# A change to a kernel

A Trainium2 kernel in raw Bass. Each change is traced through the code before it is run; then its result is given, and at the end why.

## The inputs

From the reference program:

~~~python
D_MODEL = 1024
BATCH = 1
SEQ = 512
DEPTH = 2
N_MIXERS = 4
HEAD_DIM = 64
ROPE_THETA = 500000.0
ROT_DIM = HEAD_DIM // 4
Q_BLOCK = 128
A_HEADS = 16
A_KV_HEADS = 4
A_WINDOW = 128
B_HEADS = 16
B_Q_RANK = 384
B_KV_RANK = 256
B_NOPE = 64
B_ROPE = 32
B_V = 64
C_HEADS = 16
C_KV_HEADS = 4
C_CMP_LEN = 32
C_CMP_STRIDE = 16
C_CMP_HIDDEN = 128
C_SEL_LEN = 64
C_N_SEL = 16
C_WINDOW = 512
D_HEADS = 8
D_SUB = 64
M_GROUPS = 4
M_PER_GROUP = 8
M_EXPERTS = M_GROUPS * M_PER_GROUP
M_TOPK = 2
M_HIDDEN = 512
LN_EPS = 1e-5
RMS_EPS = 1e-6
D_MIX = D_MODEL
N_GROUPS = 4
GROUP_WIDTH = D_MIX // N_GROUPS
N_HEADS_GROUP = GROUP_WIDTH // HEAD_DIM
CONF_KERNEL = 31
SHORT_KERNEL = 3
FFN_KERNEL = 3
D_FF = 2816
BLOCK_Q = 128
RET_CHUNK = 128
ROPE_BASE = 10000.0
NORM_EPS = 1e-6
N_IN_SLICES = 12
D_IN = N_IN_SLICES * GROUP_WIDTH
_drawn_inputs = setup_inputs
def setup_inputs(seed=0):
    out = dict(first_inputs(seed))
    for name, value in second_inputs(seed + 1).items():
        if name != "x":
            out[name + "_2"] = value
    return out
def setup_inputs(seed=0):
    import zlib
    import numpy as np
    out = dict(_drawn_inputs(seed))
    spreads = {}
    factors = {'b_q_norm': 7.01, 'b_kv_norm': 3.987, 'conf_dw_b_2': 2.848, 'conf_ln_b_2': 5.999}
    for name, (base, spread) in spreads.items():
        noise = np.random.default_rng([zlib.crc32(name.encode()), seed]).standard_normal(out[name].shape)
        drawn = base * np.exp(spread * noise) if base else spread * noise
        out[name] = jnp.asarray(drawn.astype(out[name].dtype))
    for name, factor in factors.items():
        out[name] = (out[name] * factor).astype(out[name].dtype)
    return out
~~~

## The kernel

This version passes the check below. Parts that the changes do not touch are left out, as marked.

~~~python
import math
from contextlib import ExitStack
import numpy as np
import concourse.bass as bass
from concourse import mybir
F32, BF16, I32, U32 = mybir.dt.float32, mybir.dt.bfloat16, mybir.dt.int32, mybir.dt.uint32
F32R = mybir.dt.float32r
ALU = mybir.AluOpType
ACT = mybir.ActivationFunctionType
AX = mybir.AxisListType
P = 128
SEQ = 512
D = 1024
NT = SEQ // P
ND = D // P
HD = 64
# ... lines 17 to 24 left out
SLOTS = 64
BELOW, WHOLE_PART = 63.0 / 128.0, 1.5 * 2.0 ** 23
MAX_BLOCKS = EXPERTS + SEQ * TOPK // SLOTS
COLS = MAX_BLOCKS + 2
MORE_COLS = COLS - (EXPERTS - 1)
# ... lines 30 to 32 left out
NO_ROW = 4096
# ... lines 34 to 44 left out
C_ICOL = C_I32 + 32
C_ISLOT = C_ICOL + COLS
C_TOK = C_ISLOT + P
C_HALF = C_TOK + NT
C_MASKA = C_HALF + 1
C_MASKS = C_MASKA + 2 * P
C_END = C_MASKS + P
# ... lines 52 to 66 left out
def constants():
# ... lines 68 to 73 left out
    c[:, C_BLK:C_BLK + P] = (i[:, None] // HD == i[None, :] // HD) / float(HD)
# ... lines 75 to 78 left out
    c[:, C_ICOL:C_ICOL + COLS] = np.arange(COLS)
    c[:, C_ISLOT:C_ISLOT + P] = i % SLOTS
    c[:, C_TOK:C_TOK + NT] = i[:, None] + P * np.arange(NT)
    c[:, C_HALF] = NO_ROW + i // SLOTS
# ... lines 83 to 116 left out
    eng.sem_inc(tick, 1)
class Core:
    def __init__(self, nc, a, out):
        self.nc, self.a, self.out, self.stale = nc, a, out, []
        self.resid = nc.alloc_sbuf_tensor("resid", [P, NT, D], F32)
        self.cst = nc.alloc_sbuf_tensor("cst", [P, C_END], F32)
        self.identb = nc.alloc_sbuf_tensor("identb", [P, P], BF16)
        self.maskab = nc.alloc_sbuf_tensor("maskab", [P, 2 * P], BF16)
        self.masksb = nc.alloc_sbuf_tensor("masksb", [P, P], BF16)
        self.rankb = nc.alloc_sbuf_tensor("rankb", [P, 2, P], BF16)
        self.ps = nc.alloc_psum_tensor("ps", [P, 8, 512], F32)
    def attention_buffers(self, st):
        self.hT, self.ring = st.sb("hT", [P, ND, SEQ]), st.sb("ring", [P, 6, 2048])
    def clear_stale(self, eng):
        for st in self.stale:
            for s in st.sems:
                eng.sem_clear(s)
    @property
    def early(self):
        return self.hT[:, :, :].rearrange("p (n a) s -> p n (a s)", n=2)
    def sweep(self, loads, work, products):
        sems = [s for st in self.stale for s in st.sems]
        half = -(-len(sems) // 2)
        with self.nc.Block(no_gpsimd_drain=True) as block:
            @block.sync
            def _(sp):
                loads(sp)
            @block.scalar
            def _(act):
                work(act)
            @block.tensor
            def _(pe):
                products(pe)
            @block.gpsimd
            def _(pool):
                for s in sems[:half]:
                    pool.sem_clear(s)
            @block.vector
            def _(dve):
                for s in sems[half:]:
                    dve.sem_clear(s)
        self.free_stale()
    def free_stale(self):
        for st in self.stale:
            st.sem_ctx.close()
        self.stale = []
    def run_on(self, pe, n):
        for _ in range(n):
            pe.matmul(self.ps[:, 6, :], self.ident, self.cst[:, 0:512], start=True, stop=True)
    def const(self, at, n=P):
        return self.cst[:, at:at + n]
    @property
    def ident(self):
        return self.const(C_ID)
def rope_tile(k, dve, link, raw, rot, tables, tmp, rotated):
    link(dve.tensor_tensor(tmp[:, 0, :], raw, tables[:, 0, :], ALU.mult))
    dve.wait_ge(*rotated)
    link(dve.tensor_tensor(tmp[:, 1, :], rot, tables[:, 1, :], ALU.mult))
class Split:
    def __init__(self, st, name, shape):
        self.hi, self.lo = st.sb(name + "_hi", shape, F32R), st.sb(name + "_lo", shape, F32R)
def split_matmul(pe, out, stationary, moving, first, last):
    pe.matmul(out, stationary[0], moving[0], start=first, stop=False)
    pe.matmul(out, stationary[0], moving[1], start=False, stop=False)
    return pe.matmul(out, stationary[1], moving[0], start=False, stop=last)
class Plan:
    def __init__(self, k, name, at):
        self.nc, self.name, self.at = k.nc, name, at
    def put(self, name, kb, shape, dt=F32):
        end = int(kb * 1024) + math.prod(shape[1:]) * (2 if dt == BF16 else 4)
        assert int(kb * 1024) % 32 == 0 and self.at + end <= self.nc.sbuf_usable_end, (name, self.at + end)
        return self.nc.alloc_sbuf_tensor_at(f"{self.name}_{name}", shape, dt, offset=self.at + int(kb * 1024))
    def split(self, name, hi_kb, lo_kb, shape):
        return self.put(name + "_hi", hi_kb, shape, F32R), self.put(name + "_lo", lo_kb, shape, F32R)
    def row(self, kb, tensors):
        out, at = [], int(kb * 1024)
        for name, shape, dt in tensors:
            out.append(self.put(name, at / 1024, shape, dt))
            at += -(-math.prod(shape[1:]) * (2 if dt == BF16 else 4) // 32) * 32
        return out
# ... lines 197 to 204 stand in the diff
        self.xs = plan.put("xs", xs_kb, [SLOTS, D])
        f, u, b = F32, U32, BF16
        self.w, = plan.row(first_kb, [("rw", [P, ND, NL], f)])
        (self.gl, self.gm, self.gi, self.ge, self.gs, self.gw, self.gf, self.ohg, self.picked, self.el, self.em, self.ei,
         self.ratio, self.den, self.ef, self.oh, self.oht, self.nb, self.ends, self.rank_f, self.blk_f, self.slot_f, self.base_f, self.val,
         self.tok, self.exp_f) = plan.row(then_kb, [
            ("gl", [P, NT, 8], f), ("gm", [P, NT, 8], f), ("gi", [P, NT, 8], u),
            ("ge", [P, NT, GROUPS], f), ("gs", [P, NT], f), ("gw", [P, NT], f), ("gf", [P, NT], f), ("ohg", [P, NT, GROUPS], f),
            ("picked", [P, NT, PER_GROUP, GROUPS], f), ("el", [P, NT, PER_GROUP], f), ("em", [P, NT, 8], f), ("ei", [P, NT, 8], u),
# ... lines 214 to 248 stand in the diff
        act.wait_ge(self.shifted, 1)
        act.activation(self.ge[:, :, :], self.ge[:, :, :], ACT.Exp).then_inc(self.expd, 1)
        act.wait_ge(self.ratioed, 1)
        act.activation(self.ratio[:, :], self.ratio[:, :], ACT.Exp).then_inc(self.expd, 1)
    def choose(self, k, dve, link, r):
        x = self
        lg = k.ps[:, 0, :].rearrange("p (t c) -> p t c", t=NT)
        link(dve.memset(x.gl[:, :, :], NEG))
        link(dve.memset(x.start[:, 0:1], float(EXPERTS)))
        dve.wait_ge(x.made, NT)
        link(dve.tensor_copy(x.gl[:, :, 0:GROUPS], lg[:, :, 0:GROUPS]))
        link(each(dve.max(x.gm[:, t, :], x.gl[:, t, :]) for t in range(NT)))
        link(each(dve.max_index(x.gi[:, t, :], x.gm[:, t, :], x.gl[:, t, :]) for t in range(NT)))
        dve.tensor_tensor(x.ge[:, :, :], x.gl[:, :, 0:GROUPS], x.gm[:, :, 0:1].to_broadcast([P, NT, GROUPS]), ALU.subtract).then_inc(x.shifted, 1)
        link(dve.tensor_copy(x.gf[:, :], x.gi[:, :, 0]))
        link(dve.tensor_tensor(x.ohg[:, :, :], k.cst[:, C_I32:C_I32 + GROUPS].unsqueeze(1).to_broadcast([P, NT, GROUPS]),
                               x.gf[:, :].unsqueeze(2).to_broadcast([P, NT, GROUPS]), ALU.is_equal))
        link(each(dve.tensor_tensor(x.picked[:, t], lg[:, t, GROUPS:NL].rearrange("p (g e) -> p e g", g=GROUPS),
                                    x.ohg[:, t, :].unsqueeze(1).to_broadcast([P, PER_GROUP, GROUPS]), ALU.mult) for t in range(NT)))
        link(dve.tensor_reduce(x.el[:, :, :], x.picked[:, :, :, :], AX.X, ALU.add))
        link(each(dve.max(x.em[:, t, :], x.el[:, t, :]) for t in range(NT)))
        link(each(dve.max_index(x.ei[:, t, :], x.em[:, t, :], x.el[:, t, :]) for t in range(NT)))
        dve.tensor_tensor(x.ratio[:, :], x.em[:, :, 1], x.em[:, :, 0], ALU.subtract).then_inc(x.ratioed, 1)
        link(dve.tensor_copy(x.ef[:, :, :], x.ei[:, :, 0:TOPK].rearrange("p t c -> p c t")))
        link(dve.scalar_tensor_tensor(x.ef[:, :, :], x.gf[:, :].unsqueeze(1).to_broadcast([P, TOPK, NT]), float(PER_GROUP), x.ef[:, :, :], ALU.mult, ALU.add))
        link(dve.tensor_tensor(x.oht[:, :, :], k.const(C_I32, 32).unsqueeze(1).to_broadcast([P, 8, EXPERTS]),
                               x.ef[:, :, :].rearrange("p c t -> p (c t)").unsqueeze(2).to_broadcast([P, 8, EXPERTS]), ALU.is_equal))
        dve.tensor_copy(x.oh[:, :, :], x.oht[:, :, :]).then_inc(x.chosen, 1)
        link(each(dve.tensor_scalar(x.tok[:, 4 * c:4 * c + 4], k.const(C_TOK, NT), k.cst[:, C_TOK:C_TOK + 1], float(-NO_ROW), ALU.subtract, ALU.add)
                  for c in range(TOPK)))
        link(each(dve.tensor_scalar(x.val[:, 4 * c:4 * c + 4], x.tok[:, 4 * c:4 * c + 4], 2.0, float(NO_ROW + 2 * SEQ * c), ALU.mult, ALU.add)
                  for c in range(TOPK)))
    def lay(self, k, dve, link, r):
        x = self
        dve.wait_ge(x.ranked, 1)
        link(dve.tensor_scalar(x.nb[:, :], k.ps[:, 2, 0:32], 1.0 / SLOTS, -1.0 / SLOTS - BELOW, ALU.mult, ALU.add))
        link(dve.tensor_scalar(x.nb[:, :], x.nb[:, :], WHOLE_PART, -WHOLE_PART, ALU.add, ALU.add))
# ... lines 286 to 291 stand in the diff
        link(dve.tensor_reduce(x.base_f[:, :], big, AX.X, ALU.add))
        link(dve.tensor_scalar(x.blk_f[:, :], x.rank_f[:, :], 1.0 / SLOTS, -BELOW, ALU.mult, ALU.add))
        link(dve.tensor_scalar(x.blk_f[:, :], x.blk_f[:, :], WHOLE_PART, -WHOLE_PART, ALU.add, ALU.add))
        link(dve.scalar_tensor_tensor(x.slot_f[:, :], x.blk_f[:, :], -float(SLOTS), x.rank_f[:, :], ALU.mult, ALU.add))
# ... lines 296 to 319 stand in the diff
        link(dve.tensor_tensor(r.weight[:, 0, :], x.gw[:, :], x.den[:, :], ALU.mult))
        link(dve.tensor_tensor(r.weight[:, 1, :], r.weight[:, 0, :], x.ratio[:, :], ALU.mult))
        dve.wait_ge(x.done, 3)
    def first_rows(self, pool, normed, r):
        pool.wait_ge(normed, NT)
        pool.memset(self.xs[:, :], 0.0).then_inc(self.emptied, 1)
        pool.wait_ge(self.emptied, 1)
        pool.wait_ge(self.x_out, 16 * NT)
        pool.wait_ge(self.done, 1)
        pool.indirect_dma_start(out=self.xs[:, :], out_offset=None, in_=r.x_dram,
                                in_offset=bass.IndirectOffsetOnAxis(ap=r.take[0:SLOTS, 0:1], axis=0),
                                bounds_check=SEQ - 1, oob_is_err=False).then_inc(r.rows_in, 16)
    def list_experts(self, k, dve, link, r, listed):
        x = self
        link(dve.tensor_tensor(x.le[:, :, :], x.end[0:1, :].unsqueeze(1).to_broadcast([1, MORE_COLS, EXPERTS]),
                               k.cst[0:1, C_ICOL + EXPERTS - 1:C_ICOL + COLS].unsqueeze(2).to_broadcast([1, MORE_COLS, EXPERTS]), ALU.is_le))
        link(dve.tensor_reduce(x.exp_f[:, :], x.le[:, :, :], AX.X, ALU.add))
        link(dve.tensor_copy(r.expert[:, EXPERTS - 1:], x.exp_f[:, :]))
        dve.tensor_copy(r.expert[:, EXPERTS - 1:EXPERTS], k.cst[0:1, C_ICOL + EXPERTS - 1:C_ICOL + EXPERTS]).then_inc(listed, 1)
def own(k, pe, t):
    for half in range(2):
        pe.matmul(k.ps[:, 2 * t + half, :], k.ident, k.resid[:, t, half * 512:(half + 1) * 512], start=True, stop=False)
class AfterMix:
    def __init__(self, st, plan, name, gain_kb, small_kb):
        self.gain, self.shift = plan.put(name + "gain", gain_kb, [P, D]), plan.put(name + "shift", gain_kb + 4, [P, D])
        self.stats, self.mv, self.lnv, self.rs, self.eps = plan.row(small_kb, [
            (name + n, shape, F32) for n, shape in (("stats", [P, NT, 2, 6]), ("mv", [P, NT, 2]), ("lnv", [P, NT]), ("rs", [P, NT]), ("eps", [P, 1]))])
        (self.gain_in, self.out_made, self.evacuated, self.counted, self.var_ready, self.logged, self.rooted, self.gained, self.normed) = (
            st.sem(name + n) for n in ("gain_in", "out_made", "evacuated", "counted", "var_ready", "logged", "rooted", "gained", "normed_x"))
    def load_gains(self, k, sp, layer, n):
        sp.dma_start(self.gain[:, :], k.a["ln_g"][layer, n:n + 1, :].to_broadcast([P, D])).then_inc(self.gain_in, 16)
        sp.dma_start(self.shift[:, :], k.a["ln_b"][layer, n:n + 1, :].to_broadcast([P, D])).then_inc(self.gain_in, 16)
    def add(self, k, dve, t, half, bank):
        n = 2 * t + half
        part = k.resid[:, t, half * 512:(half + 1) * 512]
        dve.wait_ge(self.out_made, n + 1)
        dve.scalar_tensor_tensor(part, part, ALPHA, k.ps[:, bank, :], ALU.mult, ALU.add).then_inc(self.evacuated, 1)
        dve.wait_ge(self.evacuated, n + 1)
        dve.bn_stats(self.stats[:, t, half, :], part).then_inc(self.counted, 1)
        if half:
            dve.wait_ge(self.counted, n + 1)
            dve.bn_aggr(self.mv[:, t, :], self.stats[:, t, :, :]).then_inc(self.var_ready, 1)
    def stats_of_sum(self, k, dve, t):
        for half in range(2):
            dve.bn_stats(self.stats[:, t, half, :], k.ps[:, 2 * t + half, :]).then_inc(self.counted, 1)
        dve.wait_ge(self.counted, 2 * t + 2)
        dve.bn_aggr(self.mv[:, t, :], self.stats[:, t, :, :]).then_inc(self.var_ready, 1)
    def root(self, act, t):
        act.wait_ge(self.var_ready, t + 1)
        act.activation(self.lnv[:, t:t + 1], self.mv[:, t, 1:2], ACT.Ln, bias=self.eps[:, 0:1]).then_inc(self.logged, 1)
        act.wait_ge(self.logged, t + 1)
        act.activation(self.rs[:, t:t + 1], self.lnv[:, t:t + 1], ACT.Exp, scale=-0.5).then_inc(self.rooted, 1)
    def norm(self, k, dve, t):
        self.centre(k, dve, t, k.resid[:, t, :])
        self.finish(k, dve, t)
    def centre(self, k, dve, t, src):
        if t == 0:
            dve.wait_ge(self.gain_in, 32)
        dve.wait_ge(self.var_ready, t + 1)
        dve.scalar_tensor_tensor(k.resid[:, t, :], src, self.mv[:, t, 0:1], self.gain[:, :], ALU.subtract, ALU.mult).then_inc(self.gained, 1)
    def finish(self, k, dve, t):
        x = k.resid[:, t, :]
        dve.wait_ge(self.rooted, t + 1)
        dve.wait_ge(self.gained, t + 1)
        dve.scalar_tensor_tensor(x, x, self.rs[:, t:t + 1], self.shift[:, :], ALU.mult, ALU.add).then_inc(self.normed, 1)
# ... lines 385 to 391 stand in the diff
                ins.then_inc(rt.turned, 1)
class Collect:
    def __init__(self, st, plan, rows_kb, diag_kb, before):
        self.before = before
        self.rows = [plan.put(f"rows{t}", kb, [P, TOPK, D]) for t, kb in enumerate(rows_kb)]
        self.diag = plan.put("diag", diag_kb, [P, TOPK, NT, P])
        self.y_in = [st.sem(f"y{t}") for t in range(NT)]
        self.spread, self.collected = st.sem("spread"), st.sem("collected")
    def load(self, sp, t):
        src = self.before.y_dram.rearrange("(c t p h) d -> t p c (h d)", c=TOPK, p=P, h=2)[t]
        sp.dma_start(self.rows[t][:, :, :], src).then_inc(self.y_in[t], 16)
    def diagonals(self, k, act):
        for t in range(NT):
            for c in range(TOPK):
                ins = act.activation(self.diag[:, c, t, :], k.ident, ACT.Copy, scale=self.before.weight[:, c, t:t + 1])
        ins.then_inc(self.spread, 1)
    def add(self, k, pe, t):
        pe.wait_ge(self.spread, 1)
        pe.wait_ge(self.y_in[t], 16)
        for half in range(2):
            for c in range(TOPK):
                ins = pe.matmul(k.ps[:, 2 * t + half, :], self.diag[:, c, t, :], self.rows[t][:, c, half * 512:(half + 1) * 512], start=False, stop=c == TOPK - 1)
# ... lines 414 to 420 stand in the diff
def window_layer(k, base, layer, r, weights):
    st = Stage(k.nc, "win")
    plan = Plan(k, "win", base)
    x = plan.split("x", 0, 16, [P, ND, SEQ])
    ring = [plan.split(f"w{n}", 32 + 16 * n, 40 + 16 * n, [P, 2048]) for n in range(3)]
    second_out = plan.split("w_o2", 16, 24, [P, 2048])
    raw = plan.put("raw", 80, [P, 2, 2048])
    o = plan.split("o", 96, 112, [P, ND, SEQ])
    qT, kT, v = plan.put("q", 128, [P, ND, SEQ]), plan.put("k", 144, [P, 2, SEQ]), plan.put("v", 148, [P, NT, GW])
    probs, probsT = plan.put("probs", 152, [P, 2, 4, 2 * P]), plan.put("probsT", 160, [P, 2, 4 * P])
    bare, tmp, tables = plan.put("bare", 164, [P, 2, SEQ]), plan.put("tmp", 168, [P, 2, SEQ]), plan.put("tables", 172, [P, 2, SEQ])
    am = AfterMix(st, plan, "m", 164, 181)
    rt = Routing(st, plan, k.hT, 160, 164, 172, 168, 178.5, 174.375)
    sinks, mx, nm, sm, es, rd = plan.row(181.5, [("sinks", [P, A_HEADS], F32)] + [(n, [P, 2, 4], F32) for n in ("mx", "nm", "sm", "es", "rd")])
    (ident_in, cst_in, tab_in, sink_in, cast, x_turned, x_hi, x_lo, hi_made, lo_made, proj, v_kept, bare_kept, rotated, placed, scored, maxed,
     expd, normed, turned, turned_kept, mixed, o_hi, o_lo, cleared, half_hi, half_lo, chain) = (st.sem(n) for n in (
        "ident_in", "cst_in", "tab_in", "sink_in", "cast", "x_turned", "x_hi", "x_lo", "hi_made", "lo_made", "proj", "v_kept", "bare_kept",
        "rotated", "placed", "scored", "maxed", "expd", "normed", "turned", "turned_kept", "mixed", "o_hi", "o_lo", "cleared", "half_hi", "half_lo", "chain"))
    x_in, loaded = [st.sem(f"x{t}") for t in range(NT)], [st.sem(f"loaded{n}") for n in range(2)]
    a = k.a
    K, V, Q, O = 0, 1, 2, 6
    pieces = [ring[p % 3] for p in range(6)] + [ring[0], ring[1], second_out, ring[2]]
    view = lambda p, pattern, **kw: [y[:, :].rearrange(pattern, **kw) for y in pieces[p]]
    laid = lambda p, y: y.rearrange("p (x g d) -> p g x d", g=2, d=HD) if Q <= p < O else y
    as_read = lambda p: raw[:, p % 2, :].rearrange("p (g x d) -> p g x d", g=2, d=HD) if Q <= p < O else raw[:, p % 2, :]
    tile_banks = lambda t: k.ps[:, 2 * t:2 * t + 2, :].rearrange("p b c -> p (b c)")
    by_column = lambda t: tile_banks(t).rearrange("p (j c) -> p j c", j=ND)
    cols = lambda t: slice(t * P, (t + 1) * P)
    units = WIN_UNITS
    width = lambda n: P if n == 0 else 2 * P
    pair = lambda u: 0 if u < 6 else 2 * ((u + 1) % 2)
    heads = lambda u: k.ps[:, pair(u):pair(u) + 2, :].rearrange("p b (i w) -> p (b i) w", i=2)
    tile_of = lambda u, i: 4 * units[u][1] + 2 * units[u][2] + i
    out_bank = lambda t, half: {(2, 1): 2, (3, 0): 3}.get((t, half), 7)
    bare_unit = lambda q: (0, 1, 7, 2, 7, 2, 7, 2, 7, 2)[q]
    with k.nc.Block(no_gpsimd_drain=True) as block:
        @block.sync
        def _(sp):
            def load(p):
                if p >= 2:
                    sp.wait_ge(lo_made, p - 1)
                dst = raw[:, p % 2, :]
                if p < Q:
                    sp.dma_start(dst.rearrange("p (j c) -> p j c", j=ND),
                                 a["a_w_in"][0, :, 1024 + p * GW:1024 + (p + 1) * GW].rearrange("(j p) c -> p j c", p=P)).then_inc(loaded[p % 2], 16)
                elif p < O:
                    gp, half = (p - Q) // 2, (p - Q) % 2
                    for g in range(2):
                        at = HD * (8 * gp + 4 * g + 2 * half)
                        sp.dma_start(dst.rearrange("p (g j c) -> p g j c", g=2, j=ND)[:, g],
                                     a["a_w_in"][0, :, at:at + 2 * HD].rearrange("(j p) c -> p j c", p=P)).then_inc(loaded[p % 2], 16)
                else:
                    gp, half = (p - O) // 2, (p - O) % 2
                    for g in range(2):
                        row = HD * (8 * gp + 4 * g + 2 * half)
                        sp.dma_start(raw[HD * g:HD * g + HD, p % 2, :].rearrange("d (i n) -> d i n", i=2),
                                     a["a_w_o"][0, row:row + 2 * HD, :].rearrange("(i d) n -> d i n", i=2)).then_inc(loaded[p % 2], 16)
            def x_tile(t):
                sp.dma_start(k.resid[:, t, :], a["x"][0, t * P:(t + 1) * P, :]).then_inc(x_in[t], 16)
            def keep_rows(t):
                sp.wait_ge(am.normed, t + 1)
                sp.dma_start(r.x_dram[t * P:(t + 1) * P, :], k.resid[:, t, :]).then_inc(rt.x_out, 16)
            sp.dma_start(k.cst[:, 0:P], a["k_cst"][:, 0:P]).then_inc(ident_in, 16)
            x_tile(0)
            x_tile(1)
            load(K)
            x_tile(2)
            x_tile(3)
            load(V)
            sp.dma_start(k.cst[:, P:], a["k_cst"][:, P:]).then_inc(cst_in, 16)
            sp.dma_start(tables[:, :, :], a["k_ropea"]).then_inc(tab_in, 16)
            sp.dma_start(sinks[:, :], a["a_sinks"][0:1, :].to_broadcast([P, A_HEADS])).then_inc(sink_in, 16)
            rt.load_router(k, sp, layer)
            for p in range(Q, O + 2):
                load(p)
            load(O + 2)
            load(O + 3)
            sp.wait_ge(placed, 10)
            am.load_gains(k, sp, layer, 0)
            sp.wait_ge(lo_made, len(pieces))
# ... lines 501 to 511 left out
            sp.wait_ge(rt.x_out, 16 * NT)
# ... lines 513 to 518 left out
        def _(pe):
# ... lines 520 to 524 left out
            def key_tile(i, part):
                hi, lo = view(K, "p (j c) -> p j c", j=ND)
                for j in range(ND):
                    if j == ND // 2:
                        pe.wait_ge(lo_made, K + 1)
                    ins = split_matmul(pe, k.ps[:, i, part], [y[:, j, i * P:(i + 1) * P] for y in (hi, lo)], [y[:, j, part] for y in x], j == 0, j == ND - 1)
# ... lines 531 to 536 left out
            def query_tile(m, part):
                if m % 2 == 0 and part == 0:
                    pe.wait_ge(lo_made, Q + m // 2 + 1)
                if part == 0 and m >= 2:
# ... lines 541 to 543 left out
                for j in range(4 * part, 4 * part + 4):
                    ins = split_matmul(pe, k.ps[:, bare_unit(2 + m), :], [y[:, j, i, :] for y in (hi, lo)], [y[:, j, :] for y in x],
                                       j == 0, j == ND - 1)
                if part:
                    ins.then_inc(proj, 1)
            def rotate(q):
# ... lines 550 to 552 left out
                pe.matmul(k.ps[:, 6 if q < 2 else 3, :], k.const(C_RA), bare[:, q % 2, :], start=True, stop=True).then_inc(rotated, 1)
            def scores(u):
# ... lines 555 to 557 left out
                if u >= 7:
                    pe.wait_ge(expd, u - 1)
                elif u and u < 6:
                    pe.wait_ge(expd, u)
                for g in range(2):
                    pe.matmul(k.ps[:, pair(u) + g, :].rearrange("p (i c) -> p i c", i=2)[:, :, 0:w], k.identb[:, :],
                              k.maskab[:, 2 * P - w:2 * P].unsqueeze(1).to_broadcast([P, 2, w]), start=True, stop=False)
# ... lines 565 to 570 left out
            def turn(u):
# ... lines 572 to 580 left out
                ins.then_inc(turned, 1)
# ... lines 582 to 686 left out
            rt.logits(k, pe, 0)
            out_part(3, 2)
            out_part(3, 3)
            rt.logits(k, pe, 1)
            am.turn(k, pe, rt, 2)
            rt.logits(k, pe, 2)
            am.turn(k, pe, rt, 3)
            rt.logits(k, pe, 3)
            rt.rank_and_list(k, pe)
        @block.scalar
        def _(act):
# ... lines 698 to 700 left out
            def high(p):
# ... lines 702 to 705 left out
                act.activation(laid(p, pieces[p][0][:, :]), as_read(p), ACT.Copy).then_inc(hi_made, 1)
# ... lines 707 to 713 left out
            def exps(u):
# ... lines 715 to 717 left out
                if u >= 2:
                    act.wait_ge(turned, u - 1)
# ... lines 720 to 723 left out
                ins.then_inc(expd, 1)
            def keep_turned(u):
                nk = width(units[u][0]) // P
                act.wait_ge(turned, u + 1)
# ... lines 728 to 794 left out
            copy = lambda dst, src: act.activation(dst, src, ACT.Copy)
            for t in range(2):
                for half in range(2):
                    take_turned(k, copy, act, rt, t, half)
            am.root(act, 2)
            for half in range(2):
                take_turned(k, copy, act, rt, 2, half)
            am.root(act, 3)
            take_turned(k, copy, act, rt, 3, 0)
            rt.exps(act)
        @block.vector
        def _(dve):
# ... lines 807 to 810 left out
            def low(p):
                dve.wait_ge(hi_made, p + 1)
                hi, lo = pieces[p]
                dve.tensor_tensor(laid(p, lo[:, :]), as_read(p), laid(p, hi[:, :].bitcast(F32)), ALU.subtract).then_inc(lo_made, 1)
# ... lines 815 to 830 left out
            def norms(u):
                w, b = width(units[u][0]), u % 2
                dve.wait_ge(expd, u + 1)
# ... lines 834 to 855 left out
            dve.tensor_copy(k.maskab[:, :], k.const(C_MASKA, 2 * P)).then_inc(cast, 1)
            dve.tensor_copy(k.masksb[:, :], k.const(C_MASKS)).then_inc(cast, 1)
            dve.tensor_copy(k.rankb[:, 0, :], k.const(C_TRIRANK)).then_inc(cast, 1)
            dve.tensor_copy(k.rankb[:, 1, :], k.const(C_ONE)).then_inc(cast, 1)
# ... lines 860 to 923 left out
class Routes:
    def __init__(self, nc, name):
        self.weight = nc.alloc_sbuf_tensor(f"{name}_weight", [P, TOPK, NT], F32)
        self.take = nc.alloc_sbuf_tensor(f"{name}_take", [P, COLS], I32)
        self.put = nc.alloc_sbuf_tensor(f"{name}_put", [P, COLS], I32)
        self.expert = nc.alloc_sbuf_tensor(f"{name}_expert", [1, COLS], I32)
# ... lines 930 to 944 left out
    def load(self, sp, layer, s, e, before, chunks=range(6)):
# ... lines 946 to 975 left out
def experts(k, layer, r, rt, weights, early, held):
    st = Stage(k.nc, f"moe{layer}")
    xs, xsT = rt.xs, st.sb("xsT", [P, ND, SLOTS])
    silu, hid, hidT, ys = st.sb("silu", [P, 256]), st.sb("hid", [P, 256]), st.sb("hidT", [P, 2, P]), st.sb("ys", [P, 512])
    take, put = st.sb("take", [SLOTS, 1], I32), st.sb("put", [P, 1], I32)
    (take_set, put_set, rows_turned, xsT_kept, silued, hid_kept, hid_turned, hidT_kept, ys_kept, tick_sp, tick_pool, tick_pe, chain, expert_set, grown) = (
        st.sem(n) for n in ("take_set", "put_set", "rows_turned", "xsT_kept", "silued", "hid_kept", "hid_turned", "hidT_kept",
# ... lines 983 to 988 left out
    with k.nc.Block(no_gpsimd_drain=True) as block:
# ... lines 990 to 1014 left out
        def _(pool):
            def gather(b):
                pool.tensor_copy(take[:, :], r.take[0:SLOTS, bass.ds(b, 1)]).then_inc(take_set, 1)
                wait_then_tick(pool, take_set, b, tick_pool)
                pool.indirect_dma_start(out=xs[:, :], out_offset=None, in_=r.x_dram,
                                        in_offset=bass.IndirectOffsetOnAxis(ap=take[:, 0:1], axis=0),
                                        bounds_check=SEQ - 1, oob_is_err=False).then_inc(rows_in, 16)
            n = pool.value_load(r.blocks[0:1, 0:1], **count)
            pool.wait_ge(rows_turned, 1)
            gather(1)
            def body(s, times, b):
                wait_then_tick(pool, rows_turned, b + 2, tick_pool)
# ... lines 1027 to 1037 left out
        def _(pe):
            def turn_rows():
                for j in range(ND):
                    ins = pe.transpose(k.ps[:, 0, j * SLOTS:(j + 1) * SLOTS], row_of_tile[:, j // 4, j % 4, :], k.cst[0:SLOTS, C_ID:C_ID + SLOTS])
                ins.then_inc(rows_turned, 1)
# ... lines 1043 to 1112 left out
        def _(dve):
# ... lines 1114 to 1117 left out
            dve.wait_ge(rows_turned, 1)
# ... lines 1119 to 1123 left out
            def body(s, times, b):
# ... lines 1125 to 1129 left out
                dve.wait_ge(rows_turned, b + 2)
# ... lines 1131 to 1138 left out
def latent_layer(k, base, layer, before, r, weights):
    st = Stage(k.nc, "lat")
    plan = Plan(k, "lat", base)
# ... lines 1142 to 1156 left out
    hT = plan.put("hT", 96, [P, ND, SEQ])
    cm = AfterMix(st, plan, "c", 170, 180.75)
    am = AfterMix(st, plan, "m", 170, 181.25)
    rt = Routing(st, plan, hT, 160, 164, 172, 168, 178.5, 174.375)
    gains, nm, sm, rd, rms_eps = plan.row(180.25, [("gains", [P, 5], F32), ("nm", [P, 4], F32), ("sm", [P, 4], F32), ("rd", [P, 4], F32), ("rms_eps", [P, 1], F32)])
    (tab_in, small_in, fresh, cleared, hi_made, lo_made, x_turned, x_hi, x_lo, down, c_kept, squared, summed, logged, rooted, scaled, c_hi, c_lo,
     up, bare_kept, rotated, placed, kr_made, q_kept, k_kept, v_kept, scored, maxed, expd, normed, turned, turned_kept, mixed, o_hi, o_lo, chain) = (
        st.sem(n) for n in (
            "tab_in", "small_in", "fresh", "cleared", "hi_made", "lo_made", "x_turned", "x_hi", "x_lo", "down", "c_kept", "squared", "summed",
            "logged", "rooted", "scaled", "c_hi", "c_lo", "up", "bare_kept", "rotated", "placed", "kr_made", "q_kept", "k_kept", "v_kept", "scored",
            "maxed", "expd", "normed", "turned", "turned_kept", "mixed", "o_hi", "o_lo", "chain"))
    loaded = [st.sem(f"loaded{n}") for n in range(2)]
    a = k.a
    DOWN, UQ, UKV, O = 0, 3, 6, 8
# ... lines 1171 to 1207 left out
    with k.nc.Block(no_gpsimd_drain=True) as block:
        @block.sync
        def _(sp):
# ... lines 1211 to 1225 left out
            def keep_rows(t):
                sp.wait_ge(am.normed, t + 1)
                sp.dma_start(r.x_dram[t * P:(t + 1) * P, :], k.resid[:, t, :]).then_inc(rt.x_out, 16)
# ... lines 1229 to 1259 left out
            sp.wait_ge(rt.made, NT)
            weights.load(sp, layer, 1, 1, lambda c: None, range(4, 5))
            sp.wait_ge(rt.x_out, 16 * NT)
# ... lines 1263 to 1273 left out
        def _(pe):
# ... lines 1275 to 1279 left out
            def down_tile(m, part):
# ... lines 1281 to 1284 left out
                for j in range(ND):
                    ins = split_matmul(pe, k.ps[0:down_rows(m), m, part], [y[:, j, at:at + down_rows(m)] for y in (hi, lo)], [y[:, j, part] for y in x],
                                       j == 0, j == ND - 1)
                return ins
            def add_squares(m):
                pe.wait_ge(squared, m + 1)
                lat = 0 if m < 3 else 1
                pe.matmul(k.ps[:, 6 + lat, :], k.const(C_ONE), sq[:, :], start=m in (0, 3), stop=m in (2, 4)).then_inc(summed, 1)
# ... lines 1293 to 1315 left out
            def rotate(m):
# ... lines 1317 to 1319 left out
                pe.matmul(k.ps[:, 6 + m % 2, :], k.const(C_RB), bare[:, m % 2, :], start=True, stop=True).then_inc(rotated, 1)
            def scores(u):
# ... lines 1322 to 1329 left out
                else:
                    pe.wait_ge(expd, u)
# ... lines 1332 to 1340 left out
            def turn(u, second):
                n, g = units[u]
                done = turns_to(u) + second
                pe.wait_ge(normed, u + 1)
                if done:
                    pe.wait_ge(turned_kept, done)
# ... lines 1347 to 1349 left out
                ins.then_inc(turned, 1)
# ... lines 1351 to 1416 left out
            pe.matmul(k.ps[0:B_ROPE, 6, :], k.cst[0:B_ROPE, C_RB:C_RB + B_ROPE], c_raw[0:B_ROPE, 5, :], start=True, stop=True).then_inc(rotated, 1)
# ... lines 1418 to 1440 left out
            rt.logits(k, pe, 0)
            for e in range(4, 8):
                out_part(3, e)
            rt.logits(k, pe, 1)
            am.turn(k, pe, rt, 2)
            rt.logits(k, pe, 2)
            am.turn(k, pe, rt, 3)
            rt.logits(k, pe, 3)
            rt.rank_and_list(k, pe)
        @block.scalar
        def _(act):
# ... lines 1452 to 1507 left out
            def exps(u):
                w = (units[u][0] + 1) * P
                act.wait_ge(maxed, u + 1)
                if u:
                    act.wait_ge(turned, turns_to(u))
                for i in range(4):
                    ins = act.activation(probs[:, i, 0:w], k.ps[:, i, 0:w], ACT.Exp, bias=nm[:, i:i + 1], scale=scale, accum_out=sm[:, i:i + 1])
                ins.then_inc(expd, 1)
            def keep_turned(u):
                n = units[u][0]
                for second in range(2 if n >= 2 else 1):
                    nk = min(2, n + 1 - 2 * second)
                    act.wait_ge(turned, turns_to(u) + second + 1)
# ... lines 1521 to 1585 left out
            copy = lambda dst, src: act.activation(dst, src, ACT.Copy)
            for half in range(2):
                take_turned(k, copy, act, rt, 0, half)
            for half in range(2):
                take_turned(k, copy, act, rt, 1, half)
            am.root(act, 2)
            for half in range(2):
                take_turned(k, copy, act, rt, 2, half)
            am.root(act, 3)
            take_turned(k, copy, act, rt, 3, 0)
            rt.exps(act)
        @block.vector
        def _(dve):
# ... lines 1599 to 1634 left out
            def maxes(u):
                w = (units[u][0] + 1) * P
                dve.wait_ge(scored, u + 1)
                if u:
                    dve.wait_ge(expd, u)
                link(dve.tensor_reduce(nm[:, :], k.ps[:, 0:4, 0:w], AX.X, ALU.max))
                dve.tensor_scalar(nm[:, :], nm[:, :], -scale, None, ALU.mult).then_inc(maxed, 1)
            def norms(u):
                w = (units[u][0] + 1) * P
                dve.wait_ge(expd, u + 1)
# ... lines 1645 to 1729 left out
CHUNKS, CHUNK_WIDE = ((0,), (1,), (2, 3)), (512, 384, 384)
TRI_BANKS = ((4, 5, 2), (3, 4, 5))
wide = lambda kt: SEQ - kt * P
class Rounds:
    def __init__(self, st, name, mix, norm):
        self.mix, self.norm = mix, norm
        self.squared, self.rooted, self.added, self.scaled, self.turned, self.h_hi, self.h_lo = (
            st.sem(f"{name}_{n}") for n in ("squared", "rooted", "added", "scaled", "turned", "h_hi", "h_lo"))
# ... lines 1738 to 1752 left out
def second_block(k, before):
# ... lines 1754 to 1758 left out
    plan = Plan(k, "l", k.nc.sbuf_base)
# ... lines 1760 to 1828 left out
    with k.nc.Block() as block:
        @block.sync
        def _(sp):
# ... lines 1832 to 1837 left out
            def broadcast(dst, name, l, sem):
                sp.dma_start(dst[:, :], a[name][l:l + 1, :].to_broadcast([P, D])).then_inc(sem, 16)
# ... lines 1840 to 1897 left out
        def _(pe):
            def turn(g, t):
# ... lines 1900 to 1902 left out
                ins.then_inc(g.turned, 1)
# ... lines 1904 to 1923 left out
            def in_halves(l, g, one, piece, made, turns=((), (), (3,), ())):
# ... lines 1925 to 1932 left out
                for q in range(4):
                    one(q, slice(2 * P, SEQ)).then_inc(made, 1)
            def mixer(l):
# ... lines 1936 to 1945 left out
                def pair_scores(tile, c, keys, queries, masked, made):
                    for kt in CHUNKS[c]:
                        at = TRI_AT[kt] - TRI_AT[CHUNKS[c][0]]
                        banks = [k.ps[:, 2 + 2 * (c % 2) + half, :] for half in range(2)]
                        for half in range(2):
# ... lines 1951 to 1953 left out
                            if not masked:
                                ins.then_inc(made, 1)
                        if masked:
                            for half in range(2):
                                ins = pe.matmul(banks[half][:, at:at + P], k.identb[:, :], k.masksb[:, :], start=False, stop=True)
                                if kt == CHUNKS[c][-1]:
                                    ins.then_inc(made, 1)
# ... lines 1961 to 1970 left out
                def tri(hd):
                    pe.wait_ge(x.sp_done, hd + 1)
                    for c in range(3):
# ... lines 1974 to 1976 left out
                        for kt in CHUNKS[c]:
# ... lines 1978 to 1981 left out
                            ins = pe.matmul(k.ps[:, TRI_BANKS[hd % 2][c], o:o + wide(kt)], k.const(C_TRISB), ln[:, TRI_AT[kt]:TRI_AT[kt] + wide(kt)],
                                            start=True, stop=not later)
                            for lead, part in later:
                                if kt == 0 and lead == 2:
                                    pe.wait_ge(later_summed, 3 * (SB_HEADS * l + hd) + 3)
                                ins = pe.matmul(k.ps[:, TRI_BANKS[hd % 2][c], o + lead * P:o + lead * P + part.shape[-1]], k.const(C_ONE), part,
# ... lines 1988 to 2002 left out
                def spin(m):
# ... lines 2004 to 2007 left out
                    pe.matmul(k.ps[:, 7, :], k.const(C_RR), src, start=True, stop=True).then_inc(x.spun, 1)
# ... lines 2009 to 2068 left out
                for i in range(2):
                    ins = pe.matmul(work(0, SEQ), k.const(C_ONE), gate[:, i, :], start=i == 0, stop=i == 1)
# ... lines 2071 to 2073 left out
                for i in range(2):
                    pe.matmul(work(1 + i, SEQ), k.const(C_BLK), ro[:, i, :], start=True, stop=True).then_inc(x.stat, 1)
                pe.wait_ge(x.squares, 2)
                for i in range(2):
                    ins = pe.matmul(work(3, SEQ), k.const(C_ONE), conf_sq[:, i, :], start=i == 0, stop=i == 1)
# ... lines 2079 to 2081 left out
                for i in range(2):
                    pe.matmul(work(i, SEQ), k.const(C_BLK), ret_sq[:, i, :], start=True, stop=True).then_inc(x.stat, 1)
# ... lines 2084 to 2158 left out
            def turn_parameters():
                pe.wait_ge(rows_in, DEPTH * 11 * 16)
                for l in range(DEPTH):
                    for s in range(3):
                        ins = pe.transpose(k.ps[:, 6 + l, s * P:s * P + n_par[s]], rows[0:n_par[s], l, s, :], k.cst[0:n_par[s], C_ID:C_ID + n_par[s]])
# ... lines 2164 to 2178 left out
        def _(act):
# ... lines 2180 to 2219 left out
            def finish(g, t, made):
                junk, r = xn_of(g)[t % 2], index_of(g)
                if t >= 2:
                    act.wait_ge(g.turned if g.norm else g.added, t - 1)
                if g.mix:
                    act.wait_ge(made, t + 1)
# ... lines 2226 to 2231 left out
            def split_high(g, t):
                act.wait_ge(g.turned, t + 1)
                act.activation(tile_cols(h.hi, t), by_column(t), ACT.Copy).then_inc(g.h_hi, 1)
            def finish_all(g, made):
                finish(g, 0, made)
                finish(g, 1, made)
                split_high(g, 0)
                finish(g, 2, made)
                split_high(g, 1)
                finish(g, 3, made)
# ... lines 2242 to 2425 left out
        def _(dve):
# ... lines 2427 to 2458 left out
            def mixer(l):
# ... lines 2460 to 2474 left out
                def subtract(hd):
                    for c in range(3):
                        at = TRI_AT[CHUNKS[c][0]]
                        part = z[hd % 2][:, at:at + CHUNK_WIDE[c]]
                        dve.wait_ge(x.tri_made, 3 * hd + c + 1)
                        dve.tensor_tensor(part, part, k.ps[:, TRI_BANKS[hd % 2][c], 0:CHUNK_WIDE[c]], ALU.subtract).then_inc(x.subbed, 1)
# ... lines 2481 to 2662 left out
    rt = window_layer(k, base, 0, routes[0], weights)
    experts(k, 0, routes[0], rt, weights, lambda n: down_piece(k, n), held_first)
    rt = latent_layer(k, base, 1, routes[0], routes[1], weights)
# ... lines 2666 to 2685 left out
~~~

## The check

Each version is built for the chip and then run in the instruction-level simulator with its race detector on. The run must end, and the outputs must be finite and agree with the reference within bounds. A version can fail by a data race, a semaphore race, a deadlock, NaN or inf, wrong values, a read of memory that it has not written, or a refusal by the build. The simulator fills memory that was never written with NaN and refuses most reads of bytes that still belong to an earlier tile.

## Change 1, to the kernel above

~~~diff
--- before.py
+++ after.py
@@ -197,8 +197,8 @@
 class Routing:
     def __init__(self, st, plan, hT, in_blk_kb, in_slot_kb, le_kb, xs_kb, first_kb, then_kb):
         self.hT = hT
-        self.in_blk = plan.put("in_blk", in_blk_kb, [P, 8, 4, COLS], BF16)
-        self.in_slot = plan.put("in_slot", in_slot_kb, [P, 8, P], BF16)
+        self.in_blk = plan.put("in_blk", in_blk_kb, [P, 8, 5, COLS], BF16)
+        self.in_slot = plan.put("in_slot", in_slot_kb, [P, 8, SLOTS], BF16)
         self.big = plan.put("big", in_slot_kb + 2, [P, 8, EXPERTS])
         self.near = plan.put("near", in_slot_kb + 3, [P, COLS])
         self.le = plan.put("le", le_kb, [1, MORE_COLS, EXPERTS])
@@ -214,35 +214,40 @@
             ("ratio", [P, NT], f), ("den", [P, NT], f), ("ef", [P, TOPK, NT], f), ("oh", [P, 8, EXPERTS], b), ("oht", [P, 8, EXPERTS], f),
             ("nb", [P, EXPERTS], f), ("ends", [P, 1 + EXPERTS], f), ("rank_f", [P, 8], f), ("blk_f", [P, 8], f), ("slot_f", [P, 8], f), ("base_f", [P, 8], f), ("val", [P, 8], f), ("tok", [P, 8], f), ("exp_f", [1, MORE_COLS], f)])
         self.start, self.end = self.ends[:, 0:EXPERTS], self.ends[:, 1:1 + EXPERTS]
-        (self.w_in, self.x_out, self.turned, self.taken, self.made, self.shifted, self.ratioed, self.expd, self.chosen, self.ranked, self.laid,
+        (self.w_in, self.x_out, self.turned, taken_first, taken_second, self.made, self.shifted, self.ratioed, self.expd, self.chosen, self.ranked, self.laid,
          self.listed, self.done, self.emptied, self.near_kept) = (st.sem(n) for n in (
-            "rw_in", "x_out", "rows_turned", "rows_taken", "logits", "gshifted", "ratioed", "gexpd", "chosen", "ranked", "laid", "listed", "done", "emptied", "near_kept"))
+            "rw_in", "x_out", "rows_turned", "rows_taken_first", "rows_taken_second", "logits", "gshifted", "ratioed", "gexpd", "chosen", "ranked", "laid", "listed", "done", "emptied", "near_kept"))
+        self.taken = (taken_first, taken_second)
     def load_router(self, k, sp, layer):
         for g, n, m in (("moe_w_group", 0, GROUPS), ("moe_w_expert", GROUPS, EXPERTS)):
             sp.dma_start(self.w[:, :, n:n + m], k.a[g][layer].rearrange("(j p) c -> p j c", p=P)).then_inc(self.w_in, 16)
     def logits(self, k, pe, t):
-        pe.wait_ge(self.taken, 2 * t + 2)
         if t == 0:
             pe.wait_ge(self.w_in, 32)
         for j in range(ND):
+            if j % 4 == 0:
+                pe.wait_ge(self.taken[j // 4], t + 1)
             ins = pe.matmul(k.ps[:, 0, t * P:t * P + NL], self.hT[:, j, t * P:(t + 1) * P], self.w[:, j, :], start=j == 0, stop=j == ND - 1)
         ins.then_inc(self.made, 1)
     def rank_and_list(self, k, pe):
         pe.wait_ge(self.chosen, 1)
         for a in range(8):
+            ins = pe.matmul(k.ps[:, 2, 0:32], k.rankb[:, 1, :], self.oh[:, a, :], start=a == 0, stop=a == 7)
+        ins.then_inc(self.ranked, 1)
+        for a in range(8):
             for b in range(a):
                 pe.matmul(k.ps[:, 1, a * 32:(a + 1) * 32], k.rankb[:, 1, :], self.oh[:, b, :], start=b == 0, stop=False)
-            pe.matmul(k.ps[:, 1, a * 32:(a + 1) * 32], k.rankb[:, 0, :], self.oh[:, a, :], start=a == 0, stop=True)
-        for a in range(8):
-            ins = pe.matmul(k.ps[:, 2, 0:32], k.rankb[:, 1, :], self.oh[:, a, :], start=a == 0, stop=a == 7)
+            ins = pe.matmul(k.ps[:, 1, a * 32:(a + 1) * 32], k.rankb[:, 0, :], self.oh[:, a, :], start=a == 0, stop=True)
         ins.then_inc(self.ranked, 1)
         pe.wait_ge(self.laid, 1)
         for a in range(8):
-            ins = pe.matmul(k.ps[:, 3, 0:2 * COLS], self.in_slot[:, a, :], self.in_blk[:, a, 0:2, :].rearrange("p a b -> p (a b)"), start=a == 0, stop=a == 7)
+            ins = pe.matmul(k.ps[0:SLOTS, 3, 0:2 * COLS], self.in_slot[:, a, :], self.in_blk[:, a, 0:2, :].rearrange("p a b -> p (a b)"), start=a == 0, stop=a == 7)
         ins.then_inc(self.listed, 1)
         pe.wait_ge(self.laid, 2)
-        for a in range(8):
-            ins = pe.matmul(k.ps[:, 7, 0:COLS], self.in_slot[:, a, :], self.in_blk[:, a, 2, :], start=a == 0, stop=a == 7)
+        for h in range(2):
+            for a in range(8):
+                ins = pe.matmul(k.ps[SLOTS * h:SLOTS * h + SLOTS, 7, 0:2 * COLS], self.in_slot[:, a, :], self.in_blk[:, a, 2:4, :].rearrange("p a b -> p (a b)"),
+                                start=a == 0, stop=a == 7)
         ins.then_inc(self.listed, 1)
         k.run_on(pe, 3)
     def exps(self, act):
@@ -286,6 +291,7 @@
         link(dve.tensor_scalar(x.nb[:, :], x.nb[:, :], 0.0, None, ALU.max))
         link(dve.tensor_tensor_scan(x.end, k.const(C_ONE, 32), x.nb[:, :], float(EXPERTS), ALU.mult, ALU.add))
         big = x.big[:, :, :]
+        dve.wait_ge(x.ranked, 2)
         link(dve.tensor_tensor(big, k.ps[:, 1, 0:256].rearrange("p (a e) -> p a e", a=8), x.oht[:, :, :], ALU.mult))
         link(dve.tensor_reduce(x.rank_f[:, :], big, AX.X, ALU.add))
         link(dve.tensor_tensor(big, x.oht[:, :, :], x.start.unsqueeze(1).to_broadcast([P, 8, EXPERTS]), ALU.mult))
@@ -296,24 +302,25 @@
         link(dve.scalar_tensor_tensor(x.base_f[:, :], x.blk_f[:, :], -1.0, x.base_f[:, :], ALU.add, ALU.add))
         link(dve.scalar_tensor_tensor(x.blk_f[:, :], x.blk_f[:, :], float(SLOTS), x.ef[:, :, :].rearrange("p c t -> p (c t)"), ALU.mult, ALU.add))
         link(dve.tensor_tensor(x.blk_f[:, :], x.blk_f[:, :], x.base_f[:, :], ALU.min))
-        link(dve.tensor_tensor(x.in_slot[:, :, :], k.const(C_ISLOT).unsqueeze(1).to_broadcast([P, 8, P]),
-                               x.slot_f[:, :].unsqueeze(2).to_broadcast([P, 8, P]), ALU.is_equal))
-        part, hot = lambda n: x.in_blk[:, :, n, :], x.in_blk[:, :, 3, :]
+        link(dve.tensor_tensor(x.in_slot[:, :, :], k.const(C_ISLOT, SLOTS).unsqueeze(1).to_broadcast([P, 8, SLOTS]),
+                               x.slot_f[:, :].unsqueeze(2).to_broadcast([P, 8, SLOTS]), ALU.is_equal))
+        part, hot = lambda n: x.in_blk[:, :, n, :], x.in_blk[:, :, 4, :]
         over = lambda y: y[:, :].unsqueeze(2).to_broadcast([P, 8, COLS])
         link(dve.tensor_tensor(hot, k.const(C_ICOL, COLS).unsqueeze(1).to_broadcast([P, 8, COLS]), over(x.blk_f), ALU.is_equal))
         dve.tensor_scalar(part(0), hot, k.cst[:, C_TOK:C_TOK + 1], None, ALU.mult)
         dve.tensor_tensor(part(1), hot, over(x.tok), ALU.mult).then_inc(x.laid, 1)
-        dve.tensor_tensor(part(2), hot, over(x.val), ALU.mult).then_inc(x.laid, 1)
+        dve.tensor_tensor(part(2), hot, over(x.val), ALU.mult)
+        dve.tensor_scalar(part(3), hot, k.cst[:, C_TOK:C_TOK + 1], 2.0, ALU.mult, ALU.mult).then_inc(x.laid, 1)
         dve.wait_ge(x.expd, 2)
         link(dve.tensor_reduce(x.gs[:, :], x.ge[:, :, :], AX.X, ALU.add))
         dve.wait_ge(x.listed, 1)
-        dve.tensor_copy(x.near[:, :], k.ps[:, 3, 0:COLS]).then_inc(x.near_kept, 1)
+        dve.tensor_copy(x.near[0:SLOTS, :], k.ps[0:SLOTS, 3, 0:COLS]).then_inc(x.near_kept, 1)
         dve.wait_ge(x.near_kept, 1)
-        dve.scalar_tensor_tensor(r.take[:, :], k.ps[:, 3, COLS:2 * COLS], float(NO_ROW), x.near[:, :], ALU.add, ALU.add).then_inc(x.done, 1)
+        dve.scalar_tensor_tensor(r.take[0:SLOTS, :], k.ps[0:SLOTS, 3, COLS:2 * COLS], float(NO_ROW), x.near[0:SLOTS, :], ALU.add, ALU.add).then_inc(x.done, 1)
         dve.tensor_scalar(r.blocks[:, :], x.end[0:1, EXPERTS - 1:EXPERTS], float(1 - EXPERTS), None, ALU.add).then_inc(x.done, 1)
         dve.wait_ge(x.listed, 2)
-        link(dve.scalar_tensor_tensor(x.near[:, :], x.near[:, :], 2.0, k.ps[:, 7, 0:COLS], ALU.mult, ALU.add))
-        dve.tensor_scalar(r.put[:, :], x.near[:, :], k.cst[:, C_HALF:C_HALF + 1], None, ALU.add).then_inc(x.done, 1)
+        link(dve.tensor_scalar(x.near[:, :], k.ps[:, 7, 0:COLS], k.cst[:, C_HALF:C_HALF + 1], None, ALU.add))
+        dve.tensor_tensor(r.put[:, :], x.near[:, :], k.ps[:, 7, COLS:2 * COLS], ALU.add).then_inc(x.done, 1)
         link(dve.reciprocal(x.gw[:, :], x.gs[:, :]))
         link(dve.tensor_scalar(x.den[:, :], x.ratio[:, :], 1.0, None, ALU.add))
         link(dve.reciprocal(x.den[:, :], x.den[:, :]))
@@ -385,7 +392,8 @@
     def turn(self, k, pe, rt, t):
         pe.wait_ge(self.normed, t + 1)
         if t:
-            pe.wait_ge(rt.taken, 2 * t)
+            pe.wait_ge(rt.taken[0], t)
+            pe.wait_ge(rt.taken[1], t)
         for j in range(ND):
             ins = pe.transpose(k.ps[:, 4 + j // 4, (j % 4) * P:(j % 4 + 1) * P], k.resid[:, t, j * P:(j + 1) * P], k.ident)
             if j % 4 == 3:
@@ -414,7 +422,7 @@
         ins.then_inc(self.collected, 1)
 def take_turned(k, copy, eng, rt, t, half):
     eng.wait_ge(rt.turned, 2 * t + half + 1)
-    copy(rt.hT[:, 4 * half:4 * half + 4, t * P:(t + 1) * P], k.ps[:, 4 + half, :].rearrange("p (j c) -> p j c", j=4)).then_inc(rt.taken, 1)
+    copy(rt.hT[:, 4 * half:4 * half + 4, t * P:(t + 1) * P], k.ps[:, 4 + half, :].rearrange("p (j c) -> p j c", j=4)).then_inc(rt.taken[half], 1)
 WIN_UNITS = [(0, 0, 0), (1, 0, 0), (0, 0, 1), (1, 0, 1), (0, 1, 0), (1, 1, 0), (0, 1, 1), (1, 1, 1),
              (2, 0, 0), (2, 0, 1), (2, 1, 0), (2, 1, 1), (3, 0, 0), (3, 0, 1), (3, 1, 0), (3, 1, 1)]
 WIN_DONE = [max(u for u, (n, _, _) in enumerate(WIN_UNITS) if n == t) + 1 for t in range(NT)]
~~~

### Trace

1. The hunks, in order.
- Buffers: `in_blk` goes from 4 to 5 parts and `in_slot` from 128 to `SLOTS` columns.
- Semaphores: `taken` becomes a pair, one per half of the transposed tile.
- `logits`: the one wait becomes a wait at j = 0 on `taken[0]` and one at j = 4 on `taken[1]`.
- `rank_and_list`: the totals (bank 2) come first with `ranked` 1, the ranks (bank 1) follow with `ranked` 2. The take list goes to `ps[0:SLOTS, 3]`. The put list goes to bank 7 in two partition halves of `2 * COLS` columns.
- `lay`: a wait on `ranked` 2, narrower `in_slot`, `hot` moved to part 4, new part 3, `take` on 64 partitions, and `put` from two column groups of bank 7.
- `turn` and `take_turned`: the pair of semaphores.

2. Constants. `MAX_BLOCKS` = 32 + 1024 // 64 = 48, so `COLS` = 50 and `MORE_COLS` = 19. `in_blk` is 8 * 5 * 50 * 2 = 4000 bytes (3200 before). It starts at 160 KB and `in_slot` at 164 KB, so 96 bytes remain. `in_slot` is 8 * 64 * 2 = 1024 bytes, `big` stands 2 KB above its start and `near` 3 KB above. No overlap inside `Routing`.

3. Do the 800 new bytes of `in_blk` touch a live tensor? In the window layer `probsT` is 2 * 512 * 4 = 4096 bytes at 160 KB, so it already covered both old and new extents. `part(3)` and `hot` are written after `chosen`, which follows all four logits and hence the last mix. In the latent layer some puts are left out, so what stands there at 163.1 to 163.9 KB is not visible.

4. Rank split. PE waits `chosen` 1, writes bank 2 and increments `ranked` to 1; DVE waits for 1 and reads `ps[:, 2, 0:32]`. PE is meanwhile writing bank 1. Do the two collide? The Trainium skill puts a collision on the same bank and quadrant; banks 1 and 2 differ. The first DVE read of bank 1 is `link(dve.tensor_tensor(big, k.ps[:, 1, 0:256]...`, and `dve.wait_ge(x.ranked, 2)` stands directly before it. The lines between, `nb` and the scan, read no bank 1.

5. Bank 1 values. For a = 0 only `rankb[:, 0]` runs with start=True; for a = 7 seven `rankb[:, 1]` products then the last. Each of the eight groups closes before the next start. A start clears bits and not data, so columns of closed groups survive. The increment is on the a = 7 final product, and `ins` is now bound to it. MATMULs complete in program order, so 2 covers the whole bank.

6. Take list. Stationary `in_slot[:, a, :]` is 128 by 64, output partitions 0 to 63, moving `in_blk[:, a, 0:2, :]` is 100 contiguous columns. DVE reads `k.ps[0:SLOTS, 3, ...]` only: no unwritten partition. `near[0:SLOTS]` is written, waited by `near_kept`, then read for `r.take[0:SLOTS]`. Readers of `take` are `r.take[0:SLOTS, 0:1]` in `first_rows` and `r.take[0:SLOTS, bass.ds(b, 1)]` in `gather`; both stay in 64 rows.

7. Put list. h = 0 writes partitions 0 to 63 of bank 7, h = 1 writes 64 to 127. Is output start 64 with 64 columns of the array legal? A column tile of 64 columns may start at 64, and 64 + 64 = 128 fits. Does the start of h = 1 damage h = 0? The zero region is the bank times the written quadrants: quadrants 2 and 3, not 0 and 1. Group h = 0 is closed in any case. Both use the same rows of the array, so they are column tiles and not different row tiles of a bank. The one `listed` increment on the last product covers both.

8. Who feeds parts 2 and 3? `part(2)` has no increment and `part(3)`, next on DVE, carries `laid` 2. VectorE is a strict FIFO queue with a pipeline drain between its instructions, but does part 3 completing show part 2's writes landed? The drain makes no same-engine read safe; here the reader is PE behind part 3's completion, and part 3 starts only once part 2 has drained from the pipe. Part 0 and part 1 stand in the same relation under `laid` 1. `hot` is covered by the preceding `link`, whose body is left out but whose result is read at once by part 0. PE reading parts 0 and 1 meanwhile meets no write, as parts 2 and 3 are other bytes.

9. Values. `tok` = 128t − 4096, `val` = 2 * tok + 4096 + 1024c = 256t + 1024c − 4096. For t = 0, c = 0 that is −4096; for t = 3, c = 1 it is −2304 = −9 * 256. Multiples of 256 of this size are exact in bf16. Part 3 is 2i, at most 254, exact. A filled slot gives (val + 4096 + p // 64) + 2i. The old form gave 2 * i + val + `C_HALF`, the same sum. An empty slot gives 4096 or 4097 in both.

10. Slot columns. `const(C_ISLOT, SLOTS)` is i % 64 for i < 64, thus 0 to 63. The old columns 64 to 127 repeated them; the two h passes reproduce that repetition. All `[P, 8, SLOTS]` shapes agree.

11. `near` is rewritten in full by `tensor_scalar` after the take instruction read it. Write after read: both are on VectorE, in queue order, with the `blocks` instruction and `wait_ge(x.listed, 2)` between, and the older reader streams out before. `r.put` then reads `near` after `link`, with one PSUM input only. The fp32 intermediate is at most 4097 plus a small negative sum, exact; int32 output matches `r.put`.

12. `done` counts: take 1, blocks 2, put 3. `first_rows` waits 1, and the DVE tail waits 3. Unchanged.

13. `taken`. ScalarE takes (0,0), (0,1), (1,0), (1,1), (2,0), (2,1), (3,0); the eighth is left out of the printed lines, presumably on VectorE. `taken[0]` runs 1 to 4 on ACT. `taken[1]` reaches 3 on ACT. A fourth take from another engine waits `turned` 8, which comes from `turn(3)`, itself behind `taken[1]` >= 3. So no two increments are unordered.

14. First trip: `logits(0)` waits `taken[0]` 1, reads j = 0..3 (half 0 covers 4 * 0 to 3), then `taken[1]` 1 for j = 4..7. Middle: `turn(2)` waits 2 on each before overwriting banks 4 and 5. Last: `logits(3)` waits 4 and 4. The takes themselves wait only on `turned`, so likely no cycle arises. Waiting amid an accumulation group does not disturb its bits.

15. Leftover users of the old `rt.taken` as one semaphore: none in print; both printed users are converted. One more semaphore per `Routing` goes through `st.sem`, so it enters the stale clearing as well. Window about 59 and latent about 78 named ones leave room under the 256 on the core, of which some are reserved.

16. Weighing. No step reached a fault. The riskiest new access is the put list written in two halves of bank 7; it closes by the quadrant extent of the zero region and the single `listed` increment on the last product. The early `ranked` 1 closes by `dve.wait_ge(x.ranked, 2)`. What remains open are left-out lines only. The forecast is that the version will pass.

Verdict before the run: it passes the check (chance of passing: 90 in 100).

### Result

The version failed with a data race.

~~~text
RaceCondition: Single-core race (core 0)
WRITE(win_near_80) without proper synchronization with prior op READ(win_near_80) which is DVE instruction #314, but this WRITE is only synchronized with DVE instructions through #313.
Prior Instruction I-2248 : DVE TensorScalarPtr wait:S[win_near_kept]>=1 out=[dt.int32@r0_take_set:[[50, 64], [1, 50]]] in=[dt.float32@ps_set+1586:[[4096, 64], [1, 50]], 4096, dt.float32@win_near_80_set:[[50, 64], [1, 50]]] op0=AluOpType.add reverse0=False op1=AluOpType.add reverse1=False apply_transpose=False is_tensor_scalar_addr=False is_scalar_tensor_tensor=True is_tensor_tensor_scan=False negate_second_output=False  update:S[win_done]++1
Current Instruction I-2251 : DVE TensorScalarPtr wait:S[win_listed]>=2 out=[dt.float32@win_near_80_set:[[50, 128], [1, 50]]] in=[dt.float32@ps_set+3584:[[4096, 128], [1, 50]], dt.float32@cst_set+1238:[[1623, 128], [1, 1]]] op0=AluOpType.add reverse0=False op1=AluOpType.bypass reverse1=False apply_transpose=False is_tensor_scalar_addr=False is_scalar_tensor_tensor=False is_tensor_tensor_scan=False negate_second_output=False  update:S[win_chain]++1
~~~

## Trying a fix

The message pairs two VectorE uses of `near`. The earlier, #314, reads `near[0:SLOTS]` while it makes `r.take` and increments `done`. The later writes all 128 partitions of `near` from bank 7 and is ordered only through #313, which fits the copy waited for by `near_kept`. `listed` 2 comes from PE, whose put list needs `laid` 2, not the take read. Step 11 saw this pair but relied on queue order. The old overwrite was in place, over the shape that the take instruction read; the change's `tensor_scalar` into `near` no longer reads it, and the take read is narrower. The print does not separate these two. VectorE must wait for the read to complete. `done` 2 counts take and blocks, so no new semaphore is needed. No other printed rewrite of `near` follows a read.

~~~diff
--- before.py
+++ after.py
@@ -320,4 +320,5 @@
         dve.tensor_scalar(r.blocks[:, :], x.end[0:1, EXPERTS - 1:EXPERTS], float(1 - EXPERTS), None, ALU.add).then_inc(x.done, 1)
         dve.wait_ge(x.listed, 2)
+        dve.wait_ge(x.done, 2)
         link(dve.tensor_scalar(x.near[:, :], k.ps[:, 7, 0:COLS], k.cst[:, C_HALF:C_HALF + 1], None, ALU.add))
         dve.tensor_tensor(r.put[:, :], x.near[:, :], k.ps[:, 7, COLS:2 * COLS], ALU.add).then_inc(x.done, 1)
~~~

Both increments that `done` 2 counts stand earlier on VectorE and need nothing from the new wait, so it cannot deadlock. The third increment comes after it, and the counts for the gather and the tail stay 1 and 3. The overwrite of `near` is then ordered after the take read, in both layers. The remaining risk is a second fault hidden behind the first, such as left-out users of the larger `in_blk` in the latent layer or of bank 7. Chance of passing: 88 in 100.

The patched version passed the check.

The run confirms that no race is left under the check once VectorE waits on `done` 2; it was not run on a chip. The patch cures the fault for the check and keeps the whole change. It also orders the `near` overwrite after the `blocks` instruction, which the reported race did not ask for. Waiting on `done` 1 would name the take read alone, and a separate scratch tensor would need no such wait; neither was tried.

## Why change 1 failed

The deciding rule comes from the message: a VectorE write needs a completion wait or an explicit drain that covers the earlier VectorE read of the same bytes. No such wait stood there before the change either; likely the old instruction's own read of `near`, in the same shape, satisfied the checker. On a chip, the Trainium skill calls the Vector queue strict FIFO, and `blocks` stands between the two; its stale-data measurements concern read-after-write.

On a chip. Only the checker objects to this; by the code and the pages no harm to the result on a chip follows (not run).

The trace in hindsight. Step 11 went wrong. It named the exact pair and closed it with "both are on VectorE, in queue order, with the `blocks` instruction and `wait_ge(x.listed, 2)` between". It took issue order for an order that the checker accepts, and did not ask whose completion the wait shows. The printed code had the answer: `near_kept` covers the copy alone, and no wait on `done` stood before the write. The surrounding VectorE waits and `link` calls already hinted that queue order is not enough.

Step 8 leaned on "part 3 starts only once part 2 has drained". The Trainium skill says that the drain is no data-visibility fence, and that a next op which is not held starts earlier. The patched version keeps this pair and passed, so the check does not object to it. Step 11 also called the negative sum "small", while step 9 had it as low as −4096; the arithmetic stays exact.

To carry over. When a change in raw Bass makes an instruction a pure overwrite of a scratch tensor, list the earlier same-engine readers and find a wait on an increment, or an explicit drain, that covers each one. A wait on another engine's semaphore for another operand does not serve, unless that engine's increment is itself ordered after the read's completion.
